# A change to a kernel

A Trainium2 kernel in raw Bass. Each change is traced through the code before it is run; then its result is given, and at the end why.

## The inputs

From the reference program:

~~~python
D_MODEL = 1024
BATCH = 1
SEQ = 512
DEPTH = 1
DEC_BATCH = 1
DEC_SEQ = 32
PAST_LEN = 512
CHUNK = 64
HEAD_DIM = 64
A_HEADS = 8
A_KV = 2
A_GROUP = A_HEADS // A_KV
WINDOW = 128
WIN_CHUNKS = WINDOW // CHUNK
BAND = (WIN_CHUNKS + 1) * CHUNK
B_HEADS = 8
B_KV = 2
B_GROUP = B_HEADS // B_KV
IDX_HEADS = 8
IDX_DIM = 64
TOPK_MAX = 256
Q_BLOCK = 128
N_BUCKETS = 32
MAX_DIST = 128
PLE_DIM = 256
N_GROUPS = 4
EXP_PER_GROUP = 8
N_EXPERTS = N_GROUPS * EXP_PER_GROUP
TOP_K_IN_GROUP = 2
D_EXPERT = 512
MOE_BLOCK = 128
EPS = 1e-6
ATTN_SCALE = HEAD_DIM ** -0.5
IDX_SCALE = IDX_DIM ** -0.5
IDX_HEAD_SCALE = IDX_HEADS ** -0.5
A_Q_W = A_HEADS * HEAD_DIM
A_KV_W = A_KV * HEAD_DIM
B_Q_W = B_HEADS * HEAD_DIM
B_KV_W = B_KV * HEAD_DIM
IDX_Q_W = IDX_HEADS * IDX_DIM
IN_WIDTHS = (A_Q_W, A_KV_W, A_KV_W, B_Q_W, B_KV_W, B_KV_W, IDX_Q_W, IDX_DIM, IDX_HEADS, D_MODEL, D_MODEL)
IN_SPLITS = tuple(int(v) for v in np.cumsum(IN_WIDTHS)[:-1])
IN_W = int(sum(IN_WIDTHS))
~~~

The reference program's inputs, by name, type and shape:

~~~text
x_prompt: float32 [1, 512, 1024]
x_sample: float32 [1, 32, 1024]
cache_win_k: float32 [1, 1, 128, 2, 64]
cache_win_v: float32 [1, 1, 128, 2, 64]
cache_k: float32 [1, 1, 512, 2, 64]
cache_v: float32 [1, 1, 512, 2, 64]
cache_idx_k: float32 [1, 1, 512, 64]
p_prompt: float32 [1, 1, 512, 256]
p_sample: float32 [1, 1, 32, 256]
rel_bias: float32 [32, 16]
g_attn: float32 [1, 1024]
w_in: float32 [1, 1024, 4168]
attn_sink: float32 [1, 8]
w_branch_a: float32 [1, 512, 1024]
w_branch_b: float32 [1, 512, 1024]
w_out: float32 [1, 1024, 1024]
g_ffn: float32 [1, 1024]
w_group: float32 [1, 1024, 4]
b_group: float32 [1, 4]
w_router: float32 [1, 1024, 32]
b_router: float32 [1, 32]
w_up: float32 [1, 32, 1024, 512]
w_gate: float32 [1, 32, 1024, 512]
w_down: float32 [1, 32, 512, 1024]
g_ple: float32 [1, 1024]
w_ple_gate: float32 [1, 1024, 1024]
w_ple: float32 [1, 256, 1024]
g_final: float32 [1024]
~~~

## The kernel

This version passes the check below. Parts that the changes do not touch are left out, as marked.

~~~python
from contextlib import ExitStack
import math
import numpy as np
import concourse.bass as bass
from concourse import mybir
F32 = mybir.dt.float32
BF16 = mybir.dt.bfloat16
F32R = mybir.dt.float32r
I32 = mybir.dt.int32
U32 = mybir.dt.uint32
ALU = mybir.AluOpType
ACT = mybir.ActivationFunctionType
AX = mybir.AxisListType.X
P = 128
D = 1024
KD = D // P
NP = 512
NS = 32
NT = NP + NS
# ... lines 20 to 22 left out
PAD = TILES * P
# ... lines 24 to 40 left out
QW = 256
CHUNKS = 2 * D // QW
# ... lines 43 to 66 left out
OUTPUTS = [('y_prompt', (1, NP, D)), ('y_sample', (1, NS, D)),
# ... lines 68 to 85 left out
        self.slot, self.fill, self.by, self.out, self.before = slot, fill, by, out, before
def ring(uses, slots):
    said, done, order = {}, {}, []
    for n, (name, by) in enumerate(uses):
        done[by] = done.get(by, 0) + 1
        before = (order[n - slots].by, order[n - slots].out) if n >= slots else None
# ... lines 92 to 112 left out
            if _j % 4 == 0:
                SET_LAST.append(None)
            SET_OF.append(len(SET_LAST) - 1)
            SET_LAST[-1] = len(UNITS)
            UNITS.append((_br, _b, _j))
UNITS_A = len(UNITS) // 2
SELECT_FIRST = 7
SELECT_AT = [UNITS_A + 2 + 2 * k for k in range(TOPK_S // 8 - SELECT_FIRST)]
assert SELECT_AT[-1] + 4 < GROUP_UNITS[-1][0]
AHEAD = 2
LAG = 2
COPIES = ['act' if _b != 's' else 'dve' for _br, _b, _j in UNITS]
def copied(u, by):
    return COPIES[:u + 1].count(by)
def unit_keys(br, b):
    if b == 's':
        return WIN + NS if br == 'a' else PAST + NS
    return (P if b == 0 else 2 * P) if br == 'a' else P * (b + 1)
LATE, LATE_DONE = ring(
    [((k + g, m), 'act' if k == 'g' else 'dve') for g in 'ab' for m in range(KD) for k in 'gb'], 4)
ROUTE = [0, 4, 1, 2, 3]
LAST_ORDER = [0, 4, 1, 2, 3]
LAST, LAST_DONE = ring(
    [(('pT', 0), 'act'), (('pT', 1), 'act'), (('pp', 0), 'act'), (('pp', 1), 'act'), (('h3T', 0), 'dve'), (('pp', 2), 'act'),
     (('h3T', 4), 'dve'), (('gate', 0), 'act'), (('h3T', 1), 'dve'), (('pp', 4), 'act'), (('gate', 4), 'act'),
     (('h3T', 2), 'dve'), (('gate', 1), 'act'), (('h3T', 3), 'dve'), (('pp', 3), 'act'), (('gate', 2), 'act'),
     (('gate', 3), 'act')], 4)
def score_banks(u):
    first = u % 4
    if unit_keys(*UNITS[u][:2]) <= 512:
        return [first]
    first = (first + first % 2) % 4
    return [first, first + 1]
def banks_before(u):
    return max((v for v in range(u) if set(score_banks(v)) & set(score_banks(u))), default=None)
def program(nc, A):
    ctx = ExitStack()
    with ctx:
        _program(nc, A, ctx)
def _program(nc, A, ctx):
    free_from = [(nc.sbuf_base + 31) // 32 * 32]
    twins = {}
    def twin(v, stage, lo, hi):
        t = nc.alloc_sbuf_tensor_at(name=f"{v.name}_{stage}_{lo}", shape=[P, hi - lo], dtype=F32R,
                                    offset=address[v.name] + 4 * lo)
        twins.setdefault((v.name, stage), []).append((lo, hi, t))
    address = {}
    def sb(name, shape, dt=F32):
        v = nc.alloc_sbuf_tensor_at(name=name, shape=shape, dtype=dt, offset=free_from[0])
        address[v.name] = free_from[0]
        free_from[0] += (int(np.prod(shape[1:])) * (2 if dt == BF16 else 4) + 31) // 32 * 32
        return v
    def rounded(v, stage="merge"):
        at = v.offset - v.offset // v.ap[0][0] * v.ap[0][0]
        for lo, hi, t in twins[(v.tensor.name, stage)]:
            if lo <= at < hi:
                return bass.AP(tensor=t, offset=v.offset // v.ap[0][0] * (hi - lo) + at - lo,
                               ap=[[hi - lo, v.ap[0][1]]] + [list(x) for x in v.ap[1:]])
    def sem(name):
        return ctx.enter_context(nc.semaphore(name))
    x_nat = sb("x_nat", [P, TILES, D])
    hT = sb("hT", [P, KD, PAD])
    xf = sb("xf", [P, TILES, D])
    g_fin = sb("g_fin", [P, D])
    ident = sb("ident", [P, P])
    identb = sb("identb", [P, P], BF16)
    before = sb("before", [P, P], BF16)
    onesb = sb("onesb", [P, P], BF16)
    gains = sb("gains", [P, 3, KD])
    w_rt = sb("w_rt", [P, KD, GROUPS + EXPERTS])
    b_rt = sb("b_rt", [P, GROUPS + EXPERTS])
    nrm = sb("nrm", [P, 44])
    sink_in = sb("sink_in", [P, HEADS])
    stat = sb("stat", [P, 4, 10, HEADS])
    wts = sb("wts", [P, TILES, 2])
    over_i = sb("over_i", [1, OVER + 1], I32)
    arena = sb("arena", [P, 35700])
    assert free_from[0] <= nc.sbuf_usable_end
    for v in (hT, xf):
        for stage in ("merge", "gate"):
# ... lines 193 to 202 stand in the diff
        assert lo + n <= 35700
        v = arena[:, lo:lo + n]
        v = v.bitcast(dt) if dt != F32 else v
        names = "abcd"[:len(dims)]
        if len(dims) == 1:
            return v
        return v.rearrange(f"p ({' '.join(names)}) -> p {' '.join(names)}",
                           **{k: d for k, d in zip(names[1:], dims[1:])})
    slab = [at(0, [KD, 512]), at(16, [KD, 512])]
    slab_ikw = at(16, [KD, IKW])
    slab_kvb = at(24, [KD, 256])
    slab_kva = at(16, [KD, 256])
    toep = at(32.5, [3, 16, TW], BF16)
    toep_s = at(56.5, [3, 4, WIN + NS], BF16)
    kaT = at(61, [NP + WIN + NS])
    kbT = at(64, [NP + PAST + NS])
    ikT = at(68.5, [NP + PAST + NS])
    ik_hi = at(48.5, [NP + PAST + NS])
    msk = at(73, [P + 256 + 384 + 512 + PAST + NS], BF16)
    MSK = {0: (0, P), 1: (P, 256), 2: (P + 256, 384), 3: (P + 640, 512), 's': (P + 1152, PAST + NS)}
    qx = at(80, [HEADS, NT])
    qb = at(97.25, [HEADS, NT])
    hb = hT[:, :, :].rearrange("p c t -> p (c t)")
    hT_lo = at(114.25, [KD, NT])
    score = hb[:, 0:3 * (PAST + NS)].rearrange("p (b n) -> p b n", b=3)
    rl = hb[:, 2304:2304 + 3 * (PAST + NS)].rearrange("p (b n) -> p b n", b=3)
    pT_sb = [hb[:, 2048 * k:2048 * (k + 1)].rearrange("p (h b s n) -> p h b s n", h=KV, b=4, s=2) for k in range(2)]
    pT_s = [hb[:, 2048 * k:2048 * k + KV * 5 * P].rearrange("p (h b n) -> p h b n", h=KV, b=5) for k in range(2)]
    pr = [at(131.25 + 2.125 * k, [PAST + NS]) for k in range(3)]
    tab = at(131.25, [DIST])
    tab2 = at(132.75, [DIST])
    tabp = at(134.25, [3, DIST], BF16)
    onehot = at(136.5, [DIST])
    relb = at(138, [16])
    sinks = at(139, [HEADS + 2])
    nsinks = at(139.1, [HEADS + 2])
    hT_f = xf[:, :, :].rearrange("p t n -> p (t n)")[:, 0:KD * NT].rearrange("p (c n) -> p c n", c=KD)
    score_s = xf[:, :, :].rearrange("p t n -> p (t n)")[:, KD * NT:KD * NT + PAST + NS]
    def block_score(b):
        if b == 's':
            return NS, PAST + NS, score_s[0:NS, :]
        return P, P * (b + 1), score[:, BLOCKS.index(b), 0:P * (b + 1)]
    kv_hi = {'b': at(32.5, [KD, 256]), 'a': at(40.5, [KD, 256])}
    def plane(h):
        return 2 * (h % HG) + h // HG
    def q_hi(dst, m, k):
        return dst[:, plane(2 * m + k), 0:512].rearrange("p (c n) -> p c n", c=4)
    kv = x_nat[:, :, :].rearrange("p t n -> p (t n)")
    kv_a = kv[:, 0:1280].rearrange("p (t n) -> p t n", t=TILES)
    kv_b = kv[:, 1280:2560].rearrange("p (t n) -> p t n", t=TILES)
    ik_n = kv[:, 2560:3200].rearrange("p (t n) -> p t n", t=TILES)
    iw_n = kv[:, 3200:3240].rearrange("p (t n) -> p t n", t=TILES)
    ca_k, ca_v = kv[:, 3240:3368], kv[:, 3368:3496]
    cb_k = kv[:, 3496:4008].rearrange("p (t n) -> p t n", t=4)
    cb_v = kv[:, 4008:4520].rearrange("p (t n) -> p t n", t=4)
    ci_k = kv[:, 4520:5032].rearrange("p (t r n) -> p t r n", t=4, r=2)
    xff = xf[:, :, :].rearrange("p t n -> p (t n)")
    oT = [at(24, [4, NT]), at(88.5, [4, NT])]
    c_gate = [at(0, [KD, QW]), at(32.5, [KD, QW])]
    c_br = [at(8, [4, QW]), at(40.5, [4, QW])]
    c_gate_hi = [at(12, [KD, QW]), at(44.5, [KD, QW])]
    c_br_hi = [at(20, [4, QW]), at(52.5, [4, QW])]
    oT_hi = [at(80, [4, NT]), at(56.5, [4, NT])]
    mT = at(97.25, [KD, NT])
    mT_hi = [at(24, [4, NT])[:, m, :] for m in range(4)] + [at(80, [4, NT])[:, m, :] for m in range(4)]
# ... lines 268 to 274 stand in the diff
        lo, hi = pool
        n = int(np.prod(dims)) * (2 if dt == BF16 else 4) // 4
        first = rt_at.get(lo, int(lo * 256))
        rt_at[lo] = first + n
        assert rt_at[lo] <= int(hi * 256)
        return at(first / 256, dims, dt)
    work, keep = (65, 69.25), (130.25, 131.25)
    x_turned = [hb[:, 4 * D:5 * D].rearrange("p (c t) -> p c t", c=KD), xf[:, 4, :].rearrange("p (c t) -> p c t", c=KD),
                at(78.5, [KD, NS])]
    turned_in = {0: x_turned[0], 1: x_turned[0], 2: x_turned[1], 3: x_turned[0], 4: x_turned[2]}
    pick = stat[:, :, :, :].rearrange("p a b c -> p (a b c)").rearrange("p (t k e) -> p t k e", t=TILES, k=2)
    gather_of, scatter_of = rt(keep, [PAIRS + OVER]).bitcast(U32), rt(keep, [COLS]).bitcast(U32)
    gather_now, scatter_now = rt(keep, [1]).bitcast(U32), rt(keep, [1]).bitcast(U32)
    rt_place, rt_mark, rt_pos = rt(keep, [BLK]), rt(keep, [TILES, 2]), rt(keep, [TILES, 2])
    rt_ge, rt_e21, rt_sum = rt(keep, [TILES, GROUPS]), rt(keep, [TILES, 1]), rt(keep, [TILES, 1])
    rt_lg = rt(work, [TILES, 8 + GROUPS + EXPERTS])
    rt_top, rt_gm = rt(work, [TILES, 16]), rt(work, [TILES, 8])
    rt_el, rt_t1, rt_t2 = rt(work, [EXPERTS + 8]), rt(work, [EXPERTS + 8]), rt(work, [EXPERTS + 8])
    rt_free, rt_pen = rt(work, [8 + GROUPS]), rt(work, [GROUPS])
    place_hot = rt(work, [2, 2, BLK])
    rt_thr, rt_step, rt_cnt = rt(work, [PER]), rt(work, [OVER]), rt(work, [EXPERTS])
    rt_cmp = rt(work, [EXPERTS, PER])
    rt_over = rt(work, [1])
    picks = at(69.25, [TILES, EXPERTS], BF16)
    rt_ti = at(69.75, [EXPERTS]).bitcast(I32)
    w_gu = [at(32.5, [2, KD, DE]), at(0, [2, KD, DE]), at(80, [2, KD, DE])]
    w_dn = [[at(114.25, [4, D])], [hb[:, 0:4 * D].rearrange("p (c n) -> p c n", c=4)], [at(70.5, [2, D]), at(131.25, [2, D])]]
    xsT = hb[:, 4 * D:5 * D].rearrange("p (c t) -> p c t", c=KD)
    xs = [xf[:, k, :] for k in range(3)]
    xm = xff[:, 3 * D:5 * D]
    hid = [xm[:, 0:256], xm[:, 256:512]]
    hidT = [xm[:, 512 + 256 * s:768 + 256 * s].rearrange("p (c t) -> p c t", c=2) for s in range(2)]
    ye = [xm[:, 1024:1536], xm[:, 1536:2048]]
    ot_at = [D]
    def over_rt(dims):
        n = int(np.prod(dims))
        v = xff[:, ot_at[0]:ot_at[0] + n]
        ot_at[0] += n
        assert ot_at[0] <= 3 * D
        names = "ab"[:len(dims)]
        return v if len(dims) == 1 else v.rearrange("p (a b) -> p a b", a=dims[0])
    ot_place, ot_prod = over_rt([2 * TILES, BLK]), over_rt([2 * TILES, EXPERTS])
    ot_col, ot_mark = over_rt([2 * TILES, OVER]), over_rt([2 * TILES])
    ot_nov, ot_end, ot_d, ot_zero = (over_rt([EXPERTS]) for _ in range(4))
    ot_si, ot_at_col, ot_row, ot_sel = over_rt([2 * TILES]).bitcast(I32), over_rt([2 * TILES]), over_rt([2 * TILES]), over_rt([2 * TILES])
    ot_ti = over_rt([OVER]).bitcast(I32)
    ot_exp = over_rt([OVER])[0:1]
    ot_ends = xff[0:1, 2 * D + 400:2 * D + 400 + OVER * EXPERTS].rearrange("p (k e) -> p k e", k=OVER)
    assert ot_at[0] <= 2 * D + 400
    yg = [at(kb, [2, D]) for kb in (32.5, 40.5, 48.5, 56.5, 114.25)]
    sgl = [yg[t][:, 1, :] for t in range(TILES)]
    yo = [yg[t][:, 0, :] for t in range(TILES)]
    w_pg = at(80, [KD, D])
    w_pg_hi = at(0, [KD, D])
    p_nat = at(70.5, [TILES, PLE])
    w_pl = at(131.25, [2, D])
    pT = at(65, [2, NT])
    pp_s = at(78.5, [QW])
    h3_hi = [hb[:, D * k:D * (k + 1)].rearrange("p (c t) -> p c t", c=KD) for k in range(2)]
    h3_lo = [hb[:, D * (2 + k):D * (3 + k)].rearrange("p (c t) -> p c t", c=KD) for k in range(2)]
    h3_s = hb[:, 4 * D:4 * D + KD * NS].rearrange("p (c t) -> p c t", c=KD)
    ps = ctx.enter_context(nc.psum_tensor("ps", [P, 8, 512], F32))
    def wide(slot):
        return ps[:, 2 * slot:2 * slot + 2, :].rearrange("p b n -> p (b n)")
    def scores_at(u):
        first = score_banks(u)[0]
        return ps[:, first:first + 2, :].rearrange("p b n -> p (b n)") if first < 3 else ps[:, 3, :]
    def by_half(v):
        return v.rearrange("p (a n) -> p a n", a=2)
    def banks(w, lo=0, hi=P):
        return w[lo:hi].rearrange("p (a n) -> p a n", a=2)[:, :, 0:HALF]
    ys = nc.dram_tensor("expert_rows", [4 * NT, D // 2], F32, kind="Internal").ap()
    xn_d = nc.dram_tensor("normed_rows", [NT, D], F32, kind="Internal").ap()
    toep_d = nc.dram_tensor("toeplitz", [3, 16, P, DIST], BF16, kind="Internal").ap()
    x_in = [sem(f"x_in{t}") for t in range(TILES)]
    consts_in, gains_in = sem("consts_in"), sem("gains_in")
    table_in = sem("table_in")
    slab_in = {n: sem(f"slab_in_{n}") for n in ['iq', 'ikw', 'kvb', 'qb', 'kva', 'qa']}
    cache_in = sem("cache_in")
    toep_out, toep_in = sem("toep_out"), sem("toep_in")
# ... lines 355 to 373 left out
    m_high, m_split, w_o_high, w_o_split = sem("m_high"), sem("m_split"), sem("w_o_high"), sem("w_o_split")
# ... lines 375 to 403 left out
    def tok(t):
        return slice(t * P, t * P + ROWS[t])
    block = ctx.enter_context(nc.Block())
    @block.sync
    def _(sp):
# ... lines 409 to 413 left out
        for n, g in enumerate(['g_attn', 'g_ffn', 'g_ple']):
# ... lines 415 to 432 left out
        load(g_fin[:, :], A['g_final'].unsqueeze(0).to_broadcast([P, D]), consts_in)
# ... lines 434 to 444 left out
        load(toep, bass.AP(tensor=toep_d.tensor, offset=toep_d[0].offset + P,
                           ap=[[DIST - 1, P], [16 * P * DIST, 3], [P * DIST, 16], [1, TW]]), toep_in)
        for hh in range(HG):
            for r in range(3):
                load(toep_s[32 * hh:32 * hh + NS, r],
                     bass.AP(tensor=toep_d.tensor, offset=toep_d[0].offset + (16 * r + hh) * P * DIST + P,
                             ap=[[DIST - 1, NS], [HG * P * DIST, 4], [1, WIN + NS]]), toep_in)
        def load_chunk(q):
            k, col = q % 2, q % 4 * QW
            load(c_gate[k], w_in[:, :, (C_GA, C_GB)[q // 4] + col:(C_GA, C_GB)[q // 4] + col + QW], chunk_in[k])
            for g in range(KV):
                load(c_br[k][g * HD:(g + 1) * HD], A[('w_branch_a', 'w_branch_b')[q // 4]][0].rearrange(
                    "(g h d) n -> g d h n", g=KV, h=HG)[g][:, :, col:col + QW], chunk_in[k])
# ... lines 458 to 461 left out
        for k in range(4):
            load(w_o[k], A['w_out'][0].rearrange("(c p) n -> p c n", p=P)[:, :, k * QW:(k + 1) * QW], w_o_in)
# ... lines 464 to 469 left out
        def load_gu(k, e):
            load(w_gu[k][:, 0], A['w_gate'][0, bass.ds(e, 1)].rearrange("e (p c) n -> p (e c) n", c=KD), gu_in[k])
            load(w_gu[k][:, 1], A['w_up'][0, bass.ds(e, 1)].rearrange("e (p c) n -> p (e c) n", c=KD), gu_in[k])
        def load_dn(k, e):
            parts = len(w_dn[k])
            for h in range(parts):
                load(w_dn[k][h], A['w_down'][0, bass.ds(e, 1)].rearrange("e (p h c) n -> h p (e c) n", h=parts, p=P)[h], dn_in[k])
# ... lines 477 to 482 left out
        for e in range(1, PLACES):
            for n, m in enumerate(('w_gate', 'w_up')):
# ... lines 485 to 512 left out
        with sp.If(n_over > 0):
            sp.wait_ge(ov['table'], 2)
            with sp.Fori(0, n_over) as k:
                sp.wait_ge(ov['free'], k + 1)
                e = sp.value_load(over_i[0:1, bass.ds(k, 1)], min_val=0, max_val=EXPERTS - 1)
                load(w_gu[0][:, 0], A['w_gate'][0, bass.ds(e, 1)].rearrange("e (p c) n -> p (e c) n", c=KD), ov['in'])
                load(w_gu[0][:, 1], A['w_up'][0, bass.ds(e, 1)].rearrange("e (p c) n -> p (e c) n", c=KD), ov['in'])
                load(w_dn[0][0], A['w_down'][0, bass.ds(e, 1)].rearrange("e (p c) n -> p (e c) n", p=P), ov['in'])
# ... lines 521 to 523 left out
        for t in LAST_ORDER:
            load(yg[t][0:ROWS[t]], ys.rearrange("(t k h) n -> t k (h n)", k=2, h=2)[tok(t)], gathered[t])
            if t == 4:
                load(w_pg[:, KD // 2:], w_pg_d[:, KD // 2:], w_pg_in[1])
        for i, t in enumerate(LAST_ORDER[:-1]):
# ... lines 529 to 531 left out
        for h in range(2):
            cols = slice(h * D // 2, (h + 1) * D // 2)
            sp.wait_ge(yo_ready, TILES + h)
            sp.dma_start(A['y_prompt'][0, 3 * P:4 * P, cols], yo[3][:, cols]).then_inc(y_stored[h], 16)
# ... lines 536 to 538 left out
    def _(pool):
# ... lines 540 to 556 left out
        def low_of(out, v, hi, stage="merge"):
            return pool.tensor_tensor(rounded(out, stage), v, rounded(hi, stage).bitcast(F32), ALU.subtract)
        pool.wait_ge(tabp_ready, 1)
        for c in range(KD):
            pool.wait_ge(f_high, c + 1)
            low_of(hT_lo[:, c, :], hT[:, c, 0:NT], hT_f[:, c, :]).then_inc(f_split, 1)
# ... lines 563 to 567 left out
        def low(v, hi, stage="merge"):
            return pool.tensor_tensor(rounded(v, stage), v, rounded(hi, stage).bitcast(F32), ALU.subtract)
        pool.wait_ge(sw_high, 2)
        low(slab_kva, kv_hi['a'], "front").then_inc(sw_split, 1)
        def query_weights_low(first, s, dst):
            for m in range(4):
                pool.wait_ge(sw_high, first + m)
# ... lines 575 to 614 left out
        def gather(dst, of, s):
            pool.indirect_dma_start(dst, None, xn_d, bass.IndirectOffsetOnAxis(ap=of, axis=0), bounds_check=token_bound,
                                    oob_is_err=False).then_inc(s, 16)
        def scatter(src, of, s):
            pool.indirect_dma_start(ys, bass.IndirectOffsetOnAxis(ap=of, axis=0), src, None, bounds_check=row_bound,
# ... lines 620 to 646 left out
    def _(pe):
# ... lines 648 to 652 left out
        def project(slot, lhs, n_lhs, s_in, col):
            w = wide(slot)
            for c in range(KD):
                for a in range(2):
                    mm = pe.matmul(w[:, a * 512:a * 512 + HALF], lhs(c), hT[:, c, a * HALF:(a + 1) * HALF],
                                   start=c == 0, stop=c == KD - 1)
            return mm
        def by_token(dst, s, n, t):
            for c in range(KD):
                mm = pe.matmul(dst[0:ROWS[t], 0:n], hT[:, c, tok(t)], s[:, c, 0:n], start=c == 0, stop=c == KD - 1)
            return mm
        pe.wait_ge(consts_ready, 1)
        for t in range(TILES):
# ... lines 666 to 668 left out
            for c in range(KD):
                mm = pe.transpose(w[:, c, 0:r], xf[0:r, t, c:D:KD], ident[0:r, 0:r])
# ... lines 671 to 695 left out
        for b in BLOCKS:
            for h in range(HEADS):
                w = wide(open_slot(WIDE, ('dots', b, h), wide_out))
                for i, keys in enumerate((ik_hi, ikT)):
                    if b == 's':
                        for lo, hi in ((0, PAST), (PAST, PAST + NS)):
                            mm = pe.matmul(w[0:NS, lo:hi], rounded(qx[:, h, NP:NT], "front"),
                                           rounded(keys[:, NP + lo:NP + hi], "front"), start=i == 0, stop=i == 1)
                    else:
                        mm = pe.matmul(w[:, 0:P * (b + 1)], rounded(qx[:, h, tok(b)], "front"),
                                       rounded(keys[:, 0:P * (b + 1)], "front"), start=i == 0, stop=i == 1)
                mm.then_inc(wide_full, 1)
        pe.wait_ge(f_split, KD)
        for br, s, c_k, kv_n in (('b', slab_kvb, cb_k, kv_b), ('a', slab_kva, None, kv_a)):
            pe.wait_ge(sw_split, 'ba'.index(br) + 1)
            for t in range(TILES):
                slot = open_slot(NARROW, ('kv' + br, t), narrow_out)
                for c in range(KD):
                    for k, (st, mv) in enumerate(((hT_f, kv_hi[br]), (hT_f, s), (hT_lo, kv_hi[br]))):
                        mm = pe.matmul(ps[0:ROWS[t], 6 + slot, 0:256], rounded(st[:, c, tok(t)]),
                                       rounded(mv[:, c, :], "front"), start=c == 0 and k == 0, stop=c == KD - 1 and k == 2)
# ... lines 717 to 727 left out
        for n, (q, s, dst) in enumerate((('qb', slab[0], qb), ('qa', slab[1], qx))):
            for m in range(4):
                w = wide(open_slot(WIDE, (q, m), wide_out))
                pe.wait_ge(sw_split, 3 + 4 * n + m)
                for c in range(KD):
                    hi, lo = q_hi(dst, m, c // 4)[:, c % 4, :], s[:, c, m * P:(m + 1) * P]
                    for k, (st, mv) in enumerate(((hi, hT_f), (hi, hT_lo), (lo, hT_f))):
                        for a in range(2):
                            mm = pe.matmul(w[:, a * 512:a * 512 + HALF], rounded(st, "front"),
                                           rounded(mv[:, c, a * HALF:(a + 1) * HALF]), start=c == 0 and k == 0,
# ... lines 738 to 742 left out
        def scores(u):
# ... lines 744 to 754 left out
            for lo in range(0, n, 512):
# ... lines 756 to 760 left out
                else:
                    k0 = P * (b + 1) - n
                    pe.matmul(w[:, lo:hi], q[:, j, tok(b)], kT[:, k0 + lo:k0 + hi], start=True, stop=False)
# ... lines 764 to 769 left out
                    tp = toep[:, r, hd, TW - wb:TW]
                cuts = sorted({n - wb, n} | {c for c in (512,) if n - wb < c < n})
                for lo, hi in zip(cuts, cuts[1:]):
                    mm = pe.matmul(w[:, lo:hi], identb[:, :], tp[:, lo - (n - wb):hi - (n - wb)], start=False,
                                   stop=br == 'a' and r == 2)
            if br == 'b':
                m0, _ = MSK[b]
                for lo in range(0, n, 512):
                    hi = min(n, lo + 512)
                    mm = pe.matmul(w[:, lo:hi], identb[:, :], msk[:, m0 + lo:m0 + hi], start=False, stop=True)
            mm.then_inc(s_full, 1)
        def wait_copied(u):
            for by in ('dve', 'act'):
                if copied(u, by) > 0:
                    pe.wait_ge(pt_out[by], copied(u, by))
        def turn(u):
            br, b, j = UNITS[u]
            n = unit_keys(br, b)
            pe.wait_ge(p_ready, u + 1)
            big = n > 512
            if u >= 1 and (big or unit_keys(*UNITS[u - 1][:2]) > 512):
                wait_copied(u - 1)
            elif u >= 2:
                wait_copied(u - 2)
            w = ps[:, 4:6, :].rearrange("p b n -> p (b n)")
            off = 0 if big else 512 * (u % 2)
            for k in range((n + P - 1) // P):
                m = min(P, n - k * P)
                mm = pe.transpose(w[0:m, off + k * P:off + (k + 1) * P], pr[u % 3][:, k * P:k * P + m], ident[:, :])
            mm.then_inc(pt_full, 1)
        def weigh(u):
            br, b, j = UNITS[u]
            g, n, k2 = GROUP_OF[u], unit_keys(br, b), SET_OF[u] % 2
            wait_copied(u)
            if j < 4 and g >= 2:
                pe.wait_ge(ot_out, g - 1)
            kv_n, c_v = (kv_a, [ca_v]) if br == 'a' else (kv_b, [cb_v[:, k, :] for k in range(4)])
            tiles = (n + P - 1) // P
            for k in range(tiles):
                m = min(P, n - k * P)
                for h in range(KV):
                    if b != 's':
                        v, rhs = kv_n[:, b + 1 - tiles + k, P:2 * P], pT_sb[k2][:, h, k].rearrange("p a n -> p (a n)")
                        cols = slice(j // 4 * 2 * P, (j // 4 + 1) * 2 * P)
                    else:
                        v, rhs = (c_v[k] if m == P else kv_n[0:m, 4, P:2 * P]), pT_s[k2][0:m, h, k]
                        cols = slice(0, P)
                    mm = pe.matmul(ps[h * HD:(h + 1) * HD, 6 + g % 2, cols], v[:, h * HD:(h + 1) * HD], rhs,
                                   start=k == 0, stop=k == tiles - 1)
            mm.then_inc(pv_done, 1)
        for u in range(AHEAD):
            scores(u)
        for u in range(len(UNITS) + 3):
            if u + AHEAD < len(UNITS):
                scores(u + AHEAD)
            if 2 <= u < len(UNITS) + 2:
                turn(u - 2)
            if u >= 3 and u - 3 == SET_LAST[SET_OF[u - 3]]:
                weigh(u - 3)
        def three(w, hi, lo, cols, x_hi, x_lo, planes):
            for c in range(planes):
                for k, (st, mv) in enumerate(((hi, x_hi), (hi, x_lo), (lo, x_hi))):
                    for a in range(2):
                        mm = pe.matmul(w[:, a * 512:a * 512 + HALF], rounded(st[:, c, cols]),
                                       rounded(mv[:, c, a * HALF:(a + 1) * HALF]), start=c == 0 and k == 0,
                                       stop=c == planes - 1 and k == 2)
            return mm
        pe.wait_ge(ot_out, len(GROUP_UNITS))
        for q in range(CHUNKS):
            k, n = q % 2, q // 4
            br = 'ab'[n]
            for j in range(2):
                m, cols = q % 4 * 2 + j, slice(j * P, (j + 1) * P)
                if j == 0:
                    pe.wait_ge(chunk_split, 2 * q + 1)
                w = wide(open_slot(LATE, ('g' + br, m), late_out))
                three(w, c_gate_hi[k], c_gate[k], cols, hT_f, hT_lo, KD).then_inc(late_full, 1)
                w = wide(open_slot(LATE, ('b' + br, m), late_out))
                if j == 0:
                    pe.wait_ge(chunk_split, 2 * q + 2)
# ... lines 850 to 861 stand in the diff
            for c in range(KD):
                for k in range(2):
                    for q in range(4):
                        mm = pe.matmul(w[32 * q:32 * q + NS, 0:QW], st[:, c, :],
                                       rounded(parts(q)[k][:, c, :], stage).bitcast(F32), start=c == 0 and k == 0,
                                       stop=c == KD - 1 and k == 1)
            return mm
        def turn_rows(i, slot):
            t = ROUTE[i]
            r = ROWS[t]
            w = wide(slot).rearrange("p (c t) -> p c t", c=KD)
            pe.wait_ge(rows_added, i + 1)
            for c in range(KD):
                mm = pe.transpose(w[:, c, 0:r], x_nat[0:r, t, c:D:KD], ident[0:r, 0:r])
            mm.then_inc(turn_full, 1)
        def logits(i):
            t, n = ROUTE[i], GROUPS + EXPERTS
            pe.wait_ge(turn_out, i + 1)
            for c in range(KD):
                mm = pe.matmul(ps[0:ROWS[t], LOGITS_BANK[i], 0:n], turned_in[t][:, c, 0:ROWS[t]], w_rt[:, c, :],
                               start=c == 0, stop=c == KD - 1)
            mm.then_inc(logits_full, 1)
        def ranks(i):
            r = ROWS[ROUTE[i]]
            pe.wait_ge(picks_ready, i + 1)
            for j in range(i + 1):
                t, k = ROUTE[j], ROWS[ROUTE[j]]
                mm = pe.matmul(ps[0:r, RANKS_BANK[i], RANKS + EXPERTS * i:RANKS + EXPERTS * (i + 1)],
                               before[0:k, 0:r] if j == i else onesb[0:k, 0:r], picks[0:k, t, :], start=j == 0, stop=j == i)
            mm.then_inc(ranks_full, 1)
        def index(i):
            t, r = ROUTE[i], ROWS[ROUTE[i]]
            pe.wait_ge(place_ready, i + 1)
            for k in range(2):
                mm = pe.matmul(ps[0:BLK, 7, 0:EXPERTS], place_hot[0:r, i % 2, k, :], pick[0:r, t, k, :],
                               start=i == 0 and k == 0, stop=i == TILES - 1 and k == 1)
            mm.then_inc(index_done, 1)
# ... lines 899 to 905 stand in the diff
        quarters(wide(1), mT_s, lambda q: (w_o_hi[q], w_o[q]), "merge").then_inc(rows_full, 1)
        pe.wait_ge(late_out['act'], LATE[('gb', 7)].out)
        w = wide(2)
        out_quarter(w, 1, 0)
        out_quarter(w, 1, 1)
        turn_rows(0, 0)
        out_quarter(w, 1, 2)
        turn_rows(1, 1)
        out_quarter(w, 1, 3).then_inc(rows_full, 1)
        pe.wait_ge(turn_out, 1)
        w = wide(0)
        out_quarter(w, 2, 0)
        pe.wait_ge(late_out['dve'], LATE[('bb', 7)].out)
        pe.wait_ge(router_ready, 1)
        logits(0)
        out_quarter(w, 2, 1)
        logits(1)
        out_quarter(w, 2, 2)
        turn_rows(2, 1)
        out_quarter(w, 2, 3).then_inc(rows_full, 1)
        w = wide(2)
        out_quarter(w, 3, 0)
        pe.wait_ge(turn_out, 3)
        ranks(0)
        logits(2)
        out_quarter(w, 3, 1)
        index(0)
        ranks(1)
        out_quarter(w, 3, 2)
        index(1)
        ranks(2)
        out_quarter(w, 3, 3).then_inc(rows_full, 1)
        turn_rows(3, 0)
        index(2)
        turn_rows(4, 1)
        logits(3)
        logits(4)
        ranks(3)
        index(3)
        ranks(4)
        index(4)
        for j in range(TILES):
            t, k = ROUTE[j], ROWS[ROUTE[j]]
            mm = pe.matmul(ps[:, 5, 0:EXPERTS], onesb[0:k, :], picks[0:k, t, :],
                           start=j == 0, stop=j == TILES - 1)
        mm.then_inc(index_done, 1)
        pe.wait_ge(turn_out, TILES)
        pe.wait_ge(index_ready, 3)
        def rows_turned(k):
            w = wide(0).rearrange("p (c t) -> p c t", c=KD)
            for c in range(KD):
                mm = pe.transpose(w[:, c, :], xs[k][:, c:D:KD], ident[:, :])
            return mm
        def expert_columns(k, m, c, g):
            return w_gu[k][:, m, c, :].rearrange("p m (q g j) -> p m q g j", g=2, j=2)[:, :, :, g, :]
        def gate_up(s, k, col):
            for c in range(KD):
                for g in range(2):
                    mm = pe.matmul(ps[g * BLK:(g + 1) * BLK, 2 + s, :], xsT[:, c, col:col + BLK],
                                   expert_columns(k, slice(0, 2), c, g), start=c == 0, stop=c == KD - 1)
            return mm
        def half_of_expert(k, m, bank, col):
            for c in range(KD):
                for g in range(2):
                    mm = pe.matmul(ps[g * BLK:(g + 1) * BLK, bank, col:col + 256], xsT[:, c, BLK:2 * BLK],
                                   expert_columns(k, slice(m, m + 1), c, g), start=c == 0, stop=c == KD - 1)
            return mm
        def turn_hidden(s):
            for c in range(2):
                mm = pe.transpose(ps[:, 4 + s, c * P:(c + 1) * P], hid[s][:, c:2 * P:2], ident[:, :])
            return mm
        def dn_at(k, c):
            per = 4 // len(w_dn[k])
            return w_dn[k][c // per][:, c % per, :]
        def down(s, k):
            for c in range(4):
                for g in range(2):
                    mm = pe.matmul(ps[g * BLK:(g + 1) * BLK, 6 + s, :], hidT[s][:, c % 2, c // 2 * BLK:(c // 2 + 1) * BLK],
                                   dn_at(k, c)[:, g * 512:(g + 1) * 512], start=c == 0, stop=c == 3)
            return mm
# ... lines 986 to 1050 left out
        for half, ts in enumerate(([0, 1, 2, 3], [4])):
            w = wide(open_slot(LAST, ('pT', half), last_out)).rearrange("p (c t) -> p c t", c=2)
# ... lines 1053 to 1057 left out
        def project_p(t):
            w = wide(open_slot(LAST, ('pp', t), last_out))
            for q in range(4):
                dst = w[:, q * QW:(q + 1) * QW] if t < TILES - 1 else w[32 * q:32 * q + NS, 0:QW]
                for c in range(2):
                    mm = pe.matmul(dst, pT[:, c, tok(t)], w_pl[:, c, q * QW:(q + 1) * QW], start=c == 0, stop=c == 1)
            mm.then_inc(last_full, 1)
        def turn_third(t):
# ... lines 1066 to 1068 left out
            for c in range(KD):
                mm = pe.transpose(w[:, c, 0:n], x_nat[0:n, t, c:D:KD], ident[0:n, 0:n])
            mm.then_inc(last_full, 1)
        def gate_part(w, t, c, half):
            cols = slice(half * 512, (half + 1) * 512)
            for k, (st, mv) in enumerate(((h3_hi[t % 2], w_pg_hi), (h3_hi[t % 2], w_pg), (h3_lo[t % 2], w_pg_hi))):
                mm = pe.matmul(w[:, cols], rounded(st[:, c, :], "gate"), rounded(mv[:, c, cols], "gate"),
                               start=c == 0 and k == 0, stop=c == KD - 1 and k == 2)
            return mm
        def gate(t):
            w = wide(open_slot(LAST, ('gate', t), last_out))
            pe.wait_ge(h3_split, t + 1)
            for c in range(KD):
                if t == 0:
                    pe.wait_ge(w_pg_split, c + 1)
                for half in range(2):
                    mm = gate_part(w, t, c, half)
            mm.then_inc(last_full, 1)
        def gate_sample():
            w = wide(open_slot(LAST, ('gate', 4), last_out))
            pe.wait_ge(last_out['dve'], LAST[('h3T', 4)].out)
            quarters(w, h3_s, lambda q: (w_pg_hi[:, :, q * QW:(q + 1) * QW], w_pg[:, :, q * QW:(q + 1) * QW]),
                     "gate").then_inc(last_full, 1)
        def gate_by_halves(t):
            w = wide(open_slot(LAST, ('gate', t), last_out))
            pe.wait_ge(h3_split, t + 1)
            for half in range(2):
                for c in range(KD):
                    mm = gate_part(w, t, c, half)
                mm.then_inc((half_full, last_full)[half], 1)
# ... lines 1099 to 1116 left out
    def _(act):
# ... lines 1118 to 1132 left out
        def high(dst, src, stage="merge"):
            return act.activation(rounded(dst, stage), src, ACT.Copy)
        act.wait_ge(wide_out['dve'], WIDE[('xT', 4)].out)
        for c in range(KD):
            high(hT_f[:, c, :], hT[:, c, 0:NT]).then_inc(f_high, 1)
        act.wait_ge(slab_in['kvb'], 16)
        high(kv_hi['b'], slab_kvb, "front").then_inc(sw_high, 1)
        for m in range(4):
            w = wide(close(WIDE, ('iq', m), wide_full))
            for k in range(2):
                lo = k * HD
                ins = act.activation(rounded(by_half(qx[lo:lo + HD, 2 * m + k, :]), "front"), banks(w, lo, lo + HD), ACT.Copy)
            ins.then_inc(q_high, 1)
        for i, (part, lo, cols) in enumerate((('p', 0, NP), ('s', NP, PAST + NS))):
            w = wide(close(WIDE, ('ikT', part), wide_full))
            act.activation(rounded(ik_hi[:, lo:lo + cols], "front"), w[:, 0:cols], ACT.Copy).then_inc(ik_high, 1)
# ... lines 1149 to 1199 left out
        for u, (br, b, j) in enumerate(UNITS):
# ... lines 1201 to 1230 left out
        def merged_high(m):
            act.wait_ge(late_out['dve'], LATE[('bb', m)].out)
            high(mT_hi[m], mT[:, m, :])
            act.activation(mT_s[:, m, :], mT[:, m, NP:NT], ACT.Copy).then_inc(m_high, 1)
        def w_out_high(k):
            high(w_o_hi[k], w_o[k]).then_inc(w_o_high, 1)
# ... lines 1237 to 1265 left out
        def scale(i):
# ... lines 1267 to 1270 left out
            act.dma_start(xn_d[tok(t)], xf[0:r, t, :]).then_inc(sample_stored if t == TILES - 1 else xn_stored, 16)
# ... lines 1272 to 1300 left out
        def pair(p, first=False):
            for s in range(2):
# ... lines 1303 to 1305 left out
                if not first:
# ... lines 1307 to 1334 left out
        for half, (lo, cols) in enumerate(((0, NP), (NP, NS))):
            w = wide(close(LAST, ('pT', half), last_full)).rearrange("p (c t) -> p c t", c=2)
            act.activation(pT[:, :, lo:lo + cols], w[:, :, 0:cols], ACT.Copy).then_inc(last_out['act'], 1)
        def project_p(t):
# ... lines 1339 to 1341 left out
            else:
                ins = act.activation(pp_s, w[:, 0:QW], ACT.Copy)
            ins.then_inc(last_out['act'], 1)
        def gate_weights_high(c):
            act.wait_ge(w_pg_in[c // (KD // 2)], 16)
            act.activation(rounded(w_pg_hi[:, c, :], "gate"), w_pg[:, c, :], ACT.Copy, scale=gains[:, 2, c:c + 1])\
# ... lines 1348 to 1354 left out
        def third_high(t):
# ... lines 1356 to 1358 left out
            act.activation(rounded(h3_hi[t % 2], "gate"), w, ACT.Copy).then_inc(h3_high, 1)
        def squash(t):
# ... lines 1361 to 1365 left out
            else:
                ins = act.activation(sgl[t][:, 0:QW], w[:, 0:QW], ACT.Sigmoid, scale=nrm[:, 15:16])
# ... lines 1368 to 1403 left out
        for half in range(2):
            act.wait_ge((half_full, last_full)[half], (1, LAST[('gate', 3)].fill)[half])
            cols = slice(half * 512, (half + 1) * 512)
            act.activation(sgl[3][:, cols], w[:, cols], ACT.Sigmoid, scale=nrm[:, 14:15]).then_inc(last_out['act'], 1)
        for half in range(2):
            cols = slice(half * 512, (half + 1) * 512)
            act.wait_ge(x4_ready, TILES + half)
            act.activation(yo[3][:, cols], x_nat[:, 3, cols], ACT.Square, accum_out=nrm[:, 4 + half:5 + half])\
                .then_inc(x4_squares, 1)
    @block.vector
    def _(dve):
# ... lines 1415 to 1423 left out
        def rstd(r, col, done=None, n=1):
            v, y, z = nrm[0:r, col:col + n], nrm[0:r, 32:32 + n], nrm[0:r, 38:38 + n]
            link(dve.tensor_scalar(v, v, 1.0 / D, EPS, ALU.mult, ALU.add))
# ... lines 1427 to 1441 left out
        def turned(w, r, t, g):
            return dve.tensor_tensor(hT[:, :, t * P:t * P + r], w.rearrange("p (c t) -> p c t", c=KD)[:, :, 0:r],
# ... lines 1444 to 1473 left out
        for m in range(4):
            w = wide(close(WIDE, ('iq', m), wide_full))
            dve.wait_ge(q_high, m + 1)
            for k in range(2):
                h, lo, other = 2 * m + k, k * HD, (1 - k) * HD
                ins = dve.tensor_tensor(rounded(by_half(qx[other:other + HD, h, :]), "front"), banks(w, lo, lo + HD),
                                        rounded(by_half(qx[lo:lo + HD, h, :]), "front").bitcast(F32), ALU.subtract)
# ... lines 1481 to 1488 left out
        for i, (part, lo, cols) in enumerate((('p', 0, NP), ('s', NP, PAST + NS))):
            w = wide(close(WIDE, ('ikT', part), wide_full))
            dve.wait_ge(ik_high, i + 1)
            dve.tensor_tensor(rounded(ikT[:, lo:lo + cols], "front"), w[:, 0:cols],
                              rounded(ik_hi[:, lo:lo + cols], "front").bitcast(F32), ALU.subtract).then_inc(wide_out['dve'], 1)
# ... lines 1494 to 1590 left out
        def copy_outputs(g):
# ... lines 1592 to 1597 left out
            else:
                dve.tensor_copy(o[:, :, tok(b)], ps[:, 6 + g % 2, :].rearrange("p (h n) -> p h n", h=HG))\
# ... lines 1600 to 1622 left out
        def low(v, hi, stage="merge"):
            return dve.tensor_tensor(rounded(v, stage), v, rounded(hi, stage).bitcast(F32), ALU.subtract)
        def chunk_lows(q):
            k = q % 2
            for part, (v, hi) in enumerate(((c_gate[k], c_gate_hi[k]), (c_br[k], c_br_hi[k]))):
                dve.wait_ge(chunk_high, 2 * q + part + 1)
                low(v, hi).then_inc(chunk_split, 1)
        def merge(q, j):
# ... lines 1631 to 1634 left out
            if br == 'a':
                dve.tensor_tensor(by_half(mT[:, m, :]), by_half(v), banks(w), ALU.mult).then_inc(late_out['dve'], 1)
            else:
                link(dve.tensor_tensor(by_half(v), by_half(v), banks(w), ALU.mult))
                dve.tensor_tensor(mT[:, m, :], mT[:, m, :], v, ALU.add).then_inc(late_out['dve'], 1)
        def merged_low(m):
            dve.wait_ge(m_high, m + 1)
            low(mT[:, m, :], mT_hi[m]).then_inc(m_split, 1)
        def w_out_low(k):
            dve.wait_ge(w_o_high, k + 1)
            low(w_o[k], w_o_hi[k]).then_inc(w_o_split, 1)
# ... lines 1646 to 1665 left out
        def add_rows(i, slot):
# ... lines 1667 to 1671 left out
            else:
                for q in range(4):
                    ins = dve.tensor_copy(xf[0:NS, t, q * QW:(q + 1) * QW], w[32 * q:32 * q + NS, 0:QW])
# ... lines 1675 to 1750 left out
        def turned_rows(dst, src, cols):
            return dve.tensor_tensor(dst, src, gains[:, 1, :].unsqueeze(2).to_broadcast([P, KD, cols]), ALU.mult)
# ... lines 1753 to 1798 left out
        with dve.If(n_over > 0):
# ... lines 1800 to 1832 left out
            with dve.Fori(0, n_over) as k:
                dve.wait_ge(ov['free'], k + 1)
                dve.tensor_copy(gather_now[0:BLK], gather_of[0:BLK, bass.ds(k + PAIRS, 1)])
                dve.tensor_copy(scatter_now, scatter_of[:, bass.ds(k + EXPERTS, 1)]).then_inc(ov['index'], 1)
# ... lines 1837 to 1857 left out
        def third_low(t):
            dve.wait_ge(h3_high, t + 1)
            w = wide(close(LAST, ('h3T', t), last_full)).rearrange("p (c t) -> p c t", c=KD)
            dve.tensor_tensor(rounded(h3_lo[t % 2], "gate"), w, rounded(h3_hi[t % 2], "gate").bitcast(F32), ALU.subtract)\
# ... lines 1862 to 1866 left out
        def gate_weights_low(c):
            dve.wait_ge(w_pg_high, c + 1)
            dve.scalar_tensor_tensor(rounded(w_pg[:, c, :], "gate"), w_pg[:, c, :], gains[:, 2, c:c + 1],
                                     rounded(w_pg_hi[:, c, :], "gate").bitcast(F32), ALU.mult, ALU.subtract)\
                .then_inc(w_pg_split, 1)
        def fourth(t):
# ... lines 1873 to 1876 left out
            else:
                link(dve.tensor_tensor(sgl[t][:, 0:QW], sgl[t][:, 0:QW], pp_s, ALU.mult))
                for q in range(4):
                    ins = dve.tensor_copy(yo[t][0:NS, q * QW:(q + 1) * QW], sgl[t][32 * q:32 * q + NS, 0:QW])
# ... lines 1881 to 1916 left out
        for half in range(2):
            cols = slice(half * 512, (half + 1) * 512)
            dve.wait_ge(last_out['act'], LAST[('gate', 3)].out + half)
            link(dve.tensor_tensor(sgl[3][:, cols], sgl[3][:, cols], xf[:, 3, cols], ALU.mult))
            dve.tensor_tensor(x_nat[:, 3, cols], x_nat[:, 3, cols], sgl[3][:, cols], ALU.add).then_inc(x4_ready, 1)
# ... lines 1922 to 1924 left out
        for half in range(2):
            cols = slice(half * 512, (half + 1) * 512)
            dve.scalar_tensor_tensor(yo[3][:, cols], x_nat[:, 3, cols], v, g_fin[:, cols], ALU.mult, ALU.mult)\
# ... lines 1928 to 1945 left out
~~~

## The check

Each version is built for the chip and then run in the instruction-level simulator with its race detector on. The run must end, and the outputs must be finite and agree with the reference within bounds. A version can fail by a data race, a semaphore race, a deadlock, NaN or inf, wrong values, a read of memory that it has not written, or a refusal by the build. The simulator fills memory that was never written with NaN and refuses most reads of bytes that still belong to an earlier tile.

## Change 1, to the kernel above

~~~diff
--- before.py
+++ after.py
@@ -193,10 +193,12 @@
             twin(v, stage, 0, 5 * D)
     for lo, hi in ((0, 24), (24, 32.5), (32.5, 56.5), (56.5, 65), (70.5, 78.5), (80, 97), (97.25, 114.25), (114.25, 139.25)):
         twin(arena, "merge", int(lo * 256), int(hi * 256))
+    twin(arena, "out", 0, int(139.25 * 256))
     for lo, hi in ((0, 16), (16, 24), (24, 32), (32.5, 40.5), (40.5, 48.5), (48.5, 56.5), (68.5, 73), (80, 97), (97.25, 114.25)):
         twin(arena, "front", int(lo * 256), int(hi * 256))
     for lo, hi in ((0, 32), (80, 112)):
         twin(arena, "gate", int(lo * 256), int(hi * 256))
+    twin(hT, "out", 0, 5 * D)
     def at(kb, dims, dt=F32):
         n = int(np.prod(dims)) * (2 if dt == BF16 else 4) // 4
         lo = int(kb * 256)
@@ -268,7 +270,7 @@
     sg = [at(65, [NT]), at(67.125, [NT])]
     mT_s = at(69.25, [KD, NS])
     w_o = [hb[:, KD * QW * k:KD * QW * (k + 1)].rearrange("p (c n) -> p c n", c=KD) for k in range(2)]
-    w_o += [at(131.25, [KD, QW]), at(70.5, [KD, QW])]
+    w_o += [at(70.5, [KD, QW]), at(131.25, [KD, QW])]
     w_o_hi = [at(0, [KD, QW]), at(8, [KD, QW]), at(16, [KD, QW]), at(88.5, [KD, QW])]
     rt_at = {}
     def rt(pool, dims, dt=F32):
@@ -850,12 +852,18 @@
                 if m == 0:
                     pe.wait_ge(o_split, 4 * (n + 1))
                 three(w, c_br_hi[k], c_br[k], cols, oT_hi[n], oT[n], 4).then_inc(late_full, 1)
+        def two_quarters(parts, half, m):
+            first, second = (rounded(v[:, m, :], "out") for v in parts[2 * half:2 * half + 2])
+            return bass.AP(tensor=first.tensor, offset=first.offset,
+                           ap=[list(first.ap[0]), [second.offset - first.offset, 2], [1, QW]])
         def out_quarter(w, t, q):
-            for m in range(KD):
-                if t == 0 and q == 0:
+            half = q // 2
+            cols = w[:, half * 2 * QW:(half + 1) * 2 * QW]
+            for m in range(q % 2 * (KD // 2), (q % 2 + 1) * (KD // 2)):
+                if t == 0 and half == 0:
                     pe.wait_ge(m_split, m + 1)
-                for k, (st, mv) in enumerate(((mT_hi[m], w_o_hi[q]), (mT_hi[m], w_o[q]), (mT[:, m, :], w_o_hi[q]))):
-                    mm = pe.matmul(w[:, q * QW:(q + 1) * QW], rounded(st[:, tok(t)]), rounded(mv[:, m, :]),
+                for k, (st, parts) in enumerate(((mT_hi[m], w_o_hi), (mT_hi[m], w_o), (mT[:, m, :], w_o_hi))):
+                    mm = pe.matmul(cols, rounded(st[:, tok(t)]), two_quarters(parts, half, m),
                                    start=m == 0 and k == 0, stop=m == KD - 1 and k == 2)
             return mm
         def quarters(w, st, parts, stage):
@@ -899,7 +907,7 @@
         pe.wait_ge(late_out['act'], LATE[('gb', 6)].out)
         w = wide(0)
         for q in range(4):
-            pe.wait_ge(w_o_split, q + 1)
+            pe.wait_ge(w_o_split, q // 2 * 2 + 2)
             mm = out_quarter(w, 0, q)
         mm.then_inc(rows_full, 1)
         pe.wait_ge(late_out['dve'], LATE[('bb', 6)].out)
~~~

### Trace

1. The diff, hunk by hunk.
 - Hunk 1 adds `twin(arena, "out", 0, 35648)` and `twin(hT, "out", 0, 5120)`, two F32R tensors over bytes that already have other names.
 - Hunk 2 swaps two addresses: `w_o[2]` moves to 70.5 KiB and `w_o[3]` to 131.25 KiB.
 - Hunk 3 adds `two_quarters`, and `out_quarter` now does one half (512 columns, one bank) for half of the planes `m`. The moving operand is read under stage `"out"`.
 - Hunk 4 makes the wait on `w_o_split` 2, 2, 4, 4 instead of 1, 2, 3, 4.

2. Do the new twins fit? The arena has 35700 words per partition and 139.25 * 256 = 35648. `hT` has KD * PAD = 8 * 640 = 5120 words. The names `arena_out_0` and `hT_out_0` are new. `alloc_sbuf_tensor_at` takes a fixed offset, so `free_from` does not grow. Space closes.

3. Is the built access pattern in bounds?
 - Low parts, half 0: `w_o[0]` and `w_o[1]` start at words 0 and 2048 of `hT`, step 2048.
 - Low parts, half 1: 70.5 * 256 = 18048 and 131.25 * 256 = 33600, step 15552. At m = 7 the second run starts at 33600 + 1792 = 35392 and ends at 35648, exactly the row's end.
 - High parts, half 0: words 0 and 2048. Half 1: 4096 and 22656, step 18560.
 The Trainium skill's SBUF page says a later dim is an element step within the partition, held in a 16-bit field, with 32768 failing. 15552 and 18560 fit and never leave the row. Dim 0 is `list(first.ap[0])`, one twin row. Each pair shares one tensor, so the offset difference is meaningful.

4. Is a three-dim moving operand legal against a flat output? `gate_up` already gives `expert_columns(...)` with several free dims to a 512-column bank. Here 2 * 256 = 512 elements meet `cols` of 512, one bank, the moving limit. This holds.

5. PSUM accumulation. For t = 0, `w = wide(0)` is banks 0 and 1.
 - q = 0: bank 0, m = 0..3, start at m = 0, k = 0.
 - q = 1: bank 0, m = 4..7, stop at m = 7, k = 2.
 - q = 2 and 3: the same on bank 1.
 Each product gets 8 * 3 = 24 matmuls, as before, and each group has one `start`. The groups now stay open between calls. For t = 1, banks 4 and 5, `turn_rows(1, 1)` between q = 2 and 3 writes banks 2 and 3. For t = 2, banks 0 and 1, `logits(0)` falls between q = 0 and 1, and `turn_rows(2, 1)` on banks 2 and 3 between q = 2 and 3. For t = 3, banks 4 and 5, `index` uses bank 7. `LOGITS_BANK` and `RANKS_BANK` are in left-out lines. The output tile occupies every column of its two banks, so sharing one would already be awkward, but the values are not shown.

6. Do the waits cover the halves? At t = 0, q = 0 waits for `w_o_split` 2 and `m_split` 1..4. q = 1 waits for `m_split` 5..8. q = 2 waits for `w_o_split` 4, so quarters 2 and 3 are both split. Could waiting earlier form a cycle? Between q = 0 and q = 3 of t = 0 the tensor queue increments nothing; `rows_full` comes only after q = 3. In the old code split 4 already had to arrive before that increment. No new cycle.

7. Does the address swap break a load or reuse? The four `w_o` loads run in one loop with no wait between them, so both regions have the same gate at entry. At exit, `w_dn[2]` covers 70.5 first and then 131.25, in one `load_dn`; 70.5 formerly held quarter 3, so its gate had to follow the last quarter. `w_gu[1]` covers words of `w_o_hi[0..2]` and of `mT_hi`, and `mT_hi` was needed through q = 3 already. `w_o[0]` and `w_o[1]` are still finished by q = 1 of t = 3. The waits themselves are left out, but nothing printed shows a region released sooner than its new last read.

8. Who writes the bytes of the new operands, and under which name? `w_out_high` does `high(w_o_hi[k], w_o[k])`, whose default stage is `"merge"`. `w_out_low` does `low(w_o[k], w_o_hi[k])`, also `"merge"`. So the 0 to 24 KiB words are written through the merge twin of (0, 24), 88.5 through (80, 97), 70.5 through (70.5, 78.5), 131.25 through (114.25, 139.25), and `w_o[0]`, `w_o[1]` through the merge twin of `hT`. No printed line writes anything through `"out"`. The matmul reads `rounded(v[:, m, :], "out")`, a different allocation over the same addresses.

9. Does the name matter, given equal bytes? By address the data are present and ordered by `w_o_split`, so neither NaN nor wrong numbers follow. The check, however, refuses most reads of bytes that still belong to an earlier tile. The rest of the kernel reads each rounded buffer under its writer's stage:
 - `kv_hi` is written and read as `"front"`, and `h3_hi` as `"gate"`.
 - Even plain fp32 reads go through the twin: `rounded(hi, stage).bitcast(F32)` in `low`, and `quarters(..., "merge")`.
 Reading `hi` directly would be simpler if ownership went by address alone. The new `two_quarters` is the one place where that pairing is broken. The first such read is m = 0, k = 0 of `out_quarter(w, 0, 0)`, where `arena_out_0` takes bytes last written by `arena_merge_0`.

10. Could the build stop it earlier? F32R views are made as separate tensors although `bitcast` serves bf16 and int32, which suggests a producer rule for rounded operands kept per tensor. A reader with no producer may pass such a rule with nothing to test, or be refused. The Trainium skill does not say.

11. Weighing. Arithmetic, PSUM groups, waits and bounds all close on the printed lines. The open fault is the `"out"` read of words written only as `"merge"`, met at the first out-projection matmul on every schedule. The likeliest failure is a refused read of bytes belonging to another tensor, with a build refusal over the missing rounded producer next. A pass remains possible if both checks go purely by address; then the riskiest access, the spread half 1 operand, is closed by the wait for `w_o_split` 4.

Verdict before the run: it reads memory that it has not written, or goes out of bounds (chance of passing: 40 in 100).

### Result

The version read memory that it had not written, or went out of bounds.

~~~text
RuntimeError: Attempt to read data for sbuf tensor arena_65_out_0_78 (id: 35) accessed memory that's potentially conflicting with
  - arena_65_merge_0_70 (line 156, 
~~~

## Trying a fix

Steps 8 and 9 found this: id 35 is the reader `arena_65_out_0_78`, and line 156 belongs to `arena_65_merge_0_70`, where the message is cut. Both writers, and `quarters` as second reader, must use "out", because the paired operand needs one tensor spanning distant quarters.

~~~diff
--- before.py
+++ after.py
@@ -912,5 +912,5 @@
         mm.then_inc(rows_full, 1)
         pe.wait_ge(late_out['dve'], LATE[('bb', 6)].out)
-        quarters(wide(1), mT_s, lambda q: (w_o_hi[q], w_o[q]), "merge").then_inc(rows_full, 1)
+        quarters(wide(1), mT_s, lambda q: (w_o_hi[q], w_o[q]), "out").then_inc(rows_full, 1)
         pe.wait_ge(late_out['act'], LATE[('gb', 7)].out)
         w = wide(2)
@@ -1242,5 +1242,5 @@
             act.activation(mT_s[:, m, :], mT[:, m, NP:NT], ACT.Copy).then_inc(m_high, 1)
         def w_out_high(k):
-            high(w_o_hi[k], w_o[k]).then_inc(w_o_high, 1)
+            high(w_o_hi[k], w_o[k], "out").then_inc(w_o_high, 1)
         chunk_highs(0)
         act.wait_ge(ot_out, len(GROUP_UNITS))
@@ -1651,5 +1651,5 @@
         def w_out_low(k):
             dve.wait_ge(w_o_high, k + 1)
-            low(w_o[k], w_o_hi[k]).then_inc(w_o_split, 1)
+            low(w_o[k], w_o_hi[k], "out").then_inc(w_o_split, 1)
         chunk_lows(0)
         for q in range(CHUNKS):
~~~

All printed writers and readers of the rounded output weights now share the "out" tensors, with no change of address, wait or count. The main risk is the half 1 operand: its steps of 15552 and 18560 words pass over bytes still held under "merge", such as `mT`. A check by the whole span would refuse it, while one by exact bytes would accept it. A pass is somewhat more likely than a failure. Chance of passing: 68 in 100.

The patched version was refused by the build.

~~~text
DOES NOT COMPILE: (Matmult: I-3756)Source Kernel "kernel:"File "kernel.py",line 873 [INTERNAL_ERROR] [NCC_IBIR228] State buffer allocation failed: total size of tensors that need to be allocated in state buffer to execute I-3756 exceeds state buffer per-partition capacity.
Total accessed bytes per partition: 285400
Tensor details:
arena_65_out_0_78: 142592 Bytes per Partition and total of: 18251776 Bytes in SB
arena_65: 142800 Bytes per Partition and total of: 18278400 Bytes in SB
SB partition size: 229376
[cut]
~~~

### A second try, on top of the first

The memory error is no longer what is reported, and the build now refuses a size that the first fault hid. At line 873 I-3756 names plain `arena_65` (142800 bytes) and `arena_65_out_0_78` (142592): 285392 of the 285400 counted, over 229376. That fits the matmul in `quarters`, where `mT_s` is plain arena. The wide `twin(arena, "out", ...)` set this off. `w_out_high` and `w_out_low` pair the same two tensors for k = 2 and 3. Narrower twins alone fall short: for k = 2 `low` would name arena, a high twin of 82432 and a low twin of 70400, together 295632. So those two low parts need an fp32 tensor of their own, with its "out" twin: 70400 + 70400 + 82432 = 223232. The addresses stay.

~~~diff
--- before.py
+++ after.py
@@ -194,5 +194,10 @@
     for lo, hi in ((0, 24), (24, 32.5), (32.5, 56.5), (56.5, 65), (70.5, 78.5), (80, 97), (97.25, 114.25), (114.25, 139.25)):
         twin(arena, "merge", int(lo * 256), int(hi * 256))
-    twin(arena, "out", 0, int(139.25 * 256))
+    for lo, hi in ((0, 16), (16, 96.5)):
+        twin(arena, "out", int(lo * 256), int(hi * 256))
+    w_o_raw = nc.alloc_sbuf_tensor_at(name="w_o_raw", shape=[P, 17600], dtype=F32,
+                                      offset=address[arena.name] + 4 * 18048)
+    address[w_o_raw.name] = address[arena.name] + 4 * 18048
+    twin(w_o_raw, "out", 0, 17600)
     for lo, hi in ((0, 16), (16, 24), (24, 32), (32.5, 40.5), (40.5, 48.5), (48.5, 56.5), (68.5, 73), (80, 97), (97.25, 114.25)):
         twin(arena, "front", int(lo * 256), int(hi * 256))
@@ -271,5 +276,5 @@
     mT_s = at(69.25, [KD, NS])
     w_o = [hb[:, KD * QW * k:KD * QW * (k + 1)].rearrange("p (c n) -> p c n", c=KD) for k in range(2)]
-    w_o += [at(70.5, [KD, QW]), at(131.25, [KD, QW])]
+    w_o += [w_o_raw[:, lo:lo + KD * QW].rearrange("p (c n) -> p c n", c=KD) for lo in (0, 15552)]
     w_o_hi = [at(0, [KD, QW]), at(8, [KD, QW]), at(16, [KD, QW]), at(88.5, [KD, QW])]
     rt_at = {}
~~~

The largest printed sums become 225232 bytes, for plain arena with the high twin, and 223232 for `low`, both under 229376. Each operand of `two_quarters` still lies in one tensor, with steps 15552 and 18560. The new risk is the extra name over arena bytes: a left-out line that reaches the two low parts through arena would conflict, and other build limits may follow. The printed loads and readers all go through `w_o`, so a pass is likelier than not. Chance of passing: 76 in 100.

The patched version passed the check.

The patched version passed the check but was not run on a chip. It only satisfies the simulator and the build: the names of the tensors change, while bytes, waits and counts stay, and the pairing of quarters is kept. The price is more names over arena bytes, `w_o_raw` and its "out" twin among them. The second try says that the build refuses "a size that the first fault hid"; that is wrong. In change 1 no printed instruction names both plain arena and its wide "out" twin: the first patch brought them together, in `quarters` and in `w_out_high` and `w_out_low`. "So those two low parts need" says too much: splitting the second half's matmuls would avoid the wide operands. The last 8 of the 285400 bytes stay unexplained. The second forecast counted on left-out lines not reaching those parts through arena.

## Why change 1 failed

The simulator's rule, as the check and the message suggest, goes by tensor: for most reads, the reader must hold the bytes under the name that wrote them. Before the change `out_quarter` called `rounded` with its default `"merge"`, the stage of both writers. By the code, the addresses are the same and `w_o_split` precedes the matmuls, so the objection shown is the simulator's ownership rule; no chip run is shown.

The second fault came with the first patch, not with change 1, and follows a rule of the build: for one instruction it adds up the full size of each SBUF tensor that the instruction names, also where those tensors overlap, and the sum must fit one partition. The accessed slices do not matter. Before the change plain arena was paired with merge twins of at most 25 KiB. An operand that spans two distant quarters needs a twin that covers both and all that lies between them, so the remedy was to keep arena out of the instructions that name both wide twins.

On a chip. Only the checker objects to this; by the code and the pages no harm to the result on a chip follows (not run).

The trace in hindsight. The forecast of the first failure was right, and steps 8 and 9 decided it. The recounts hold: 35648 words, steps 2048, 15552 and 18560, end 35648, 24 matmuls per group. Step 2's "Space closes" holds for the addresses; the sum on which the second run failed arose only with the first patch, and that try did not add it up. Small slips: steps 2 and 9 say "`arena_out_0`" and step 9 "`arena_merge_0`", where the message has the number 65 in each name. The first result settles step 11's doubt whether address alone counts. Step 10 guessed at a producer rule; the build's refusal, when it came, was over size. Steps 5 and 7 rested partly on left-out lines (`LOGITS_BANK`, `RANKS_BANK`, the waits that release regions).

To carry over. When a change adds a second named tensor over bytes that another tensor writes, look for a write under the new name before its first read; this simulator refuses most such reads even where the addresses and the semaphore order are right. Then add up the full sizes of the tensors that each instruction names, since the build counts overlapping ones separately.
